# Transformer layer mixing sparse, differential and memory attention branches through gates

A Trainium2 kernel in Tile, and a series of changes to it. Each change is traced through the code, then its result is given.

The kernel normalises the input, transposes it into `H4` as high and low F32R halves, and multiplies it by weights staged through `wr` tiles into `w`, with three matmuls per product in `mm3`. Queries, keys, values, gates and memory projections go to DRAM tiles such as `qa_d`, `sg_d`, `tm_d`, `mk_d` and `mv_d`. The units of `unit_b` run under `manual_schedule` with gate matmuls from the generator `fill` pumped between their steps; `attn_a`, the remaining gates and the memory projections follow. Branches b and c are then combined, and `stage1` and `stage2` add branch a, project with `w_out` and apply the last layer norm. Tile's dependency tracking and the slots of each tag order the engines and the DMAs.

## The inputs

The reference program's inputs, by name, type and shape:

~~~text
x: float32 [1, 2048, 1024]
mem: float32 [1, 256, 1024]
ln_in_g: float32 [1024]
ln_in_b: float32 [1024]
w_in: float32 [1, 1024, 7592]
w_mem_kv: float32 [1, 1024, 1024]
diff_lambda: float32 [1, 4, 64]
diff_norm_g: float32 [1, 128]
w_proj_a: float32 [1, 512, 1024]
w_proj_b: float32 [1, 512, 1024]
w_proj_c: float32 [1, 512, 1024]
w_out: float32 [1, 1024, 1024]
ln_g: float32 [1, 1024]
ln_b: float32 [1, 1024]
~~~

## The kernel

This version passes the check below. Parts that the changes do not touch are left out, as marked.

~~~python
import math
from contextlib import ExitStack
import concourse.bass as bass
import concourse.tile as tile
from concourse import mybir
from concourse._compat import with_exitstack
from concourse.masks import make_identity
F32 = mybir.dt.float32
F32R = mybir.dt.float32r
BF16 = mybir.dt.bfloat16
F16 = mybir.dt.float16
I32 = mybir.dt.int32
AF = mybir.ActivationFunctionType
ALU = mybir.AluOpType
AX = mybir.AxisListType
PSUM = bass.MemoryType.PSUM
DRAM = bass.MemoryType.DRAM
S = 2048
D = 1024
NB = S // 128
NP = NB // 2
NQ = NB // 4
KT = D // 128
TOPK = 256
EPS = 1e-5
ALPHA = 2.0 ** 0.25
LAM_INIT = 0.8 - 0.6 * math.exp(0.0)
NEG = -1e30
LOW = -3e38
LAM_MAX = 1e24
PB = 6
EC = 1024
GV = 3
AHEAD = 1
EARLY = 4
WO = (1, 1)
YT = 8
YO = 1
APR = 2
GB = (4, 10)
FILL = (3.2, 0.08)
SQ_SCALE = 2.0 ** -80
SQ_LIM = 3.4028234663852886e38 * SQ_SCALE
C_AQ, C_AK, C_AV, C_AG = 0, 512, 576, 640
C_IQ, C_IK, C_IW = 1152, 1408, 1440
C_BQ, C_BK, C_BV, C_BG = 1448, 1960, 2472, 2984
C_CQ, C_CG, C_MG = 3496, 4008, 4520
IN_W = 7592
W_AI = 424
@with_exitstack
def tile_layer(ctx, tc, x, mem, ln_in_g, ln_in_b, w_in, w_mem_kv, diff_lambda, diff_norm_g,
               w_proj_a, w_proj_b, w_proj_c, w_out, ln_g, ln_b, rope, out):
    nc = tc.nc
    V, A, G, PE, SP = nc.vector, nc.scalar, nc.gpsimd, nc.tensor, nc.sync
    def rows(ap1d, n):
        return bass.AP(tensor=ap1d.tensor, offset=ap1d.offset, ap=[[0, 128], [1, n]])
    def split(H, L, src, eh, el):
        if eh is G:
            G.tensor_scalar(H, src, 1.0, 1.0, op0=ALU.mult, op1=ALU.mult)
        elif eh is A:
            A.copy(H, src)
        else:
            V.tensor_copy(H, src)
        el.tensor_tensor(L, src, H.bitcast(F32), op=ALU.subtract)
    def mm3(ps, lH, lL, rH, rL, start, stop):
        PE.matmul(ps, lH, rH, start=start, stop=False)
        PE.matmul(ps, lH, rL, start=False, stop=False)
        PE.matmul(ps, lL, rH, start=False, stop=stop)
    dr = ctx.enter_context(tc.tile_pool(name="dr", bufs=1, space=DRAM))
    def dram(name, shape, dt=F32):
        return dr.tile(shape, dt, name=name)
    ht_d = [dram(f"ht_d{p}", [128, 2, KT, 256]) for p in range(4)]
    h_d = [dram(f"h_d{b}", [128, D]) for b in range(NB)]
    qa_d = [[dram(f"qa_d{j}_{p}", [2, 256, 256]) for p in range(NP)] for j in range(2)]
    qi_d = [[dram(f"qi_d{j}_{p}", [2, 128, 256]) for p in range(NP)] for j in range(2)]
    ka_d = dram("ka_d", [128, S])
    va_d = dram("va_d", [128, NB, 128])
    ki_d = dram("ki_d", [128, S])
    iw_d = dram("iw_d", [128, NB, 8])
    bias_d = [dram(f"bias_d{b}", [128, (b + 1) * 128], BF16) for b in range(NB)]
    qb_d = [[dram(f"qb_d{j}_{p}", [2, 256, 256]) for p in range(NP)] for j in range(2)]
    kb_d = [[dram(f"kb_d{j}_{q}", [2, 256, 512]) for q in range(NQ)] for j in range(2)]
    vb_d = [[dram(f"vb_d{j}_{p}", [2, 128, 2, 256]) for p in range(NP)] for j in range(2)]
    mk_d = dram("mk_d", [128, 4, 2, 256])
    mv_d = dram("mv_d", [128, 2, 4, 2, 128])
    cq_d = [dram(f"cq_d{q}", [128, 4, 2, 512]) for q in range(NQ)]
    sg_d = [[dram(f"sg_d{r}_{q}", [128, 4, 512]) for q in range(NQ)] for r in range(3)]
    tm_d = [[dram(f"tm_d{r}_{q}", [128, KT, 512]) for q in range(NQ)] for r in range(3)]
    oa_d = [dram(f"oa_d{b}", [128, 512]) for b in range(NB)]
    ob_d = [dram(f"ob_d{b}", [128, 512]) for b in range(NB)]
    mg_d = [dram(f"mg_d{p}", [128, KT, 256]) for p in range(NP)]
    const = ctx.enter_context(tc.tile_pool(name="const", bufs=1))
    idf = const.tile([128, 128], F32, name="idf")
    make_identity(nc, idf)
    idr = const.tile([128, 128], F32R, name="idr")
    V.tensor_copy(idr, idf)
    diag = const.tile([128, 128], F32, name="diag")
    V.memset(diag, 0.0)
    V.memset(diag[0:64, 64:128], NEG)
    mhalf = const.tile([128, 1], F32, name="mhalf")
    V.memset(mhalf, -0.5)
    def rstd_of(pool, dst, var, mul):
        G.tensor_scalar(dst, var, mul, EPS, op0=ALU.mult, op1=ALU.add)
        G.tensor_tensor(dst, dst, mhalf, op=ALU.pow)
    def norm_stats(pool, src, n=2):
        st = pool.tile([128, 4, 6], F32, name="st")[:, :n]
        for i in range(n):
            V.bn_stats(st[:, i], src[:, D // n * i:D // n * (i + 1)])
        mv = pool.tile([128, 2], F32, name="mv")
        V.bn_aggr(mv, st)
        rs = pool.tile([128, 1], F32, name="rs")
        rstd_of(pool, rs, mv[:, 1:2], 1.0)
        return mv[:, 0:1], rs
    def rope_apply(pool, view, nh, half, c0, p):
        w = 2 * half
        r = rp[:, 2 * p:2 * p + 2]
        ct = r[:, :, None, c0:c0 + w].to_broadcast([128, 2, nh, w])
        sn = r[:, :, None, c0 + w:c0 + w + half].to_broadcast([128, 2, nh, half])
        sp = r[:, :, None, c0 + w + half:c0 + 2 * w].to_broadcast([128, 2, nh, half])
        t = pool.tile([128, 2, nh, w], F32, name="rt", tag="rt", bufs=2)
        last_rope[0] = G.tensor_tensor(t[:, :, :, :half], view[:, :, :, half:w], sn, op=ALU.mult).ins
        G.tensor_tensor(t[:, :, :, half:w], view[:, :, :, :half], sp, op=ALU.mult)
        G.tensor_tensor(view[:, :, :, :w], view[:, :, :, :w], ct, op=ALU.mult)
        G.tensor_tensor(view[:, :, :, :w], view[:, :, :, :w], t, op=ALU.add)
    def w_view(w, r0, nk, c0, n):
        return bass.AP(tensor=w.tensor, offset=w.offset + r0 * w.shape[-1] + c0,
                       ap=[[w.shape[-1], 128], [128 * w.shape[-1], nk], [1, n]])
    def pool(name, bufs, space=None, side="left"):
        kw = {} if space is None else {"space": space}
        return tc.alloc_tile_pool(name=name, bufs=bufs, side=side, reuse_waits="tile", **kw)
    hTp = pool("hTp", 1)
    H4 = hTp.tile([128, 2, 2, KT, 512], F32R, name="H4")
    early = [True]
    last_rope = [None]
    def hT_of(b):
        return H4[:, b // 4 % 2, :, :, 128 * (b % 4):128 * (b % 4 + 1)]
    dw = pool("dw", 2)
    p1 = pool("p1", 3)
    dp = pool("dp", 2)
# ... lines 140 to 144 left out
    rp = dp.tile([128, NB, 48], F32, name="rp", bufs=1)
    gin = dp.tile([128, D], F32, name="gin", bufs=1)
    bin_ = dp.tile([128, D], F32, name="bin", bufs=1)
    xin = {}
    def load_x(b, pl):
        xin[b] = pl.tile([128, D], F32, name="xt")
        SP.dma_start(xin[b], x[b * 128:(b + 1) * 128, :])
    load_x(0, xp)
    def part_hT(h, xt, i, bank, t0):
        psp, tag, nb = bank
        ps = psp.tile([128, 4, 128], F32, name="psT", tag=tag, bufs=nb)
        for c in range(4):
            PE.transpose(ps[:, c], xt[:, c * 128:(c + 1) * 128], idf)
        split(h[:, 0, 4 * i:4 * i + 4, t0:t0 + 128], h[:, 1, 4 * i:4 * i + 4, t0:t0 + 128], ps, A, V)
    def to_hT(h, xt, banks, t0=0):
        for i in range(2):
            part_hT(h, xt[:, 512 * i:512 * (i + 1)], i, banks[i % len(banks)], t0)
    def prologue(b, banks):
        xt = xin[b]
        mu, rs = norm_stats(p1, xt)
        if b < 8:
            nb = p1.tile([128, 1], F32, name="nb")
            G.tensor_scalar(nb, mu, rs, -1.0, op0=ALU.mult, op1=ALU.mult)
            A.activation(xt, xt, AF.Identity, bias=nb, scale=rs)
        else:
            V.tensor_scalar(xt, xt, mu, rs, op0=ALU.subtract, op1=ALU.mult)
        (V if b < GV else G).tensor_tensor(xt, xt, gin, op=ALU.mult)
        V.tensor_tensor(xt, xt, bin_, op=ALU.add)
        SP.dma_start(h_d[b], xt)
        to_hT(hT_of(b), xt, banks)
    def pair_of(p):
        return H4[:, p // 2 % 2, :, :, 256 * (p % 2):256 * (p % 2) + 256].bitcast(F32)
    def save_hT(p):
        SP.dma_start(ht_d[p], pair_of(p))
    def reload(p):
        SP.dma_start(pair_of(p), ht_d[p])
    def heads_out(o, groups, stores):
        n = len(groups)
        e = dp.tile([128, 2, n, 2, 128], F32R, name="de", bufs=4)
        pt = dq2.tile([128, n, 2, 128], F32, name="psT")
        for u, (c0, cn) in enumerate(groups):
            for i in range(2):
                PE.transpose(pt[:cn, u, i], o[:, i, c0:c0 + cn], idf)
        for u0, u1 in ((0, 2),) if groups[-1][1] == 128 else ((0, n - 1), (n - 1, n)):
            cn = groups[u0][1]
            with tc.high_priority():
                split(e[:cn, 0, u0:u1], e[:cn, 1, u0:u1], pt[:cn, u0:u1], A, V)
        ef = e.bitcast(F32)
        for dst, src in stores(ef):
            SP.dma_start(dst, src)
    def load_win(cols, eh=G, el=G, rpool=None):
        w = dw.tile([128, 2, KT, 256], F32R, name="w")
        n = sum(c for _, c in cols)
        for i in range(2):
            if rpool is None:
                raw = dw.tile([128, 4, 256], F32, name="wr", bufs=1)
            else:
                raw = rpool.tile([128, 4, 256], F32, name="wr")
            o0 = 0
            for c0, cn in cols:
                SP.dma_start(raw[:, :, o0:o0 + cn], w_view(w_in, i * 512, 4, c0, cn))
                o0 += cn
            split(w[:, 0, 4 * i:4 * i + 4, :n], w[:, 1, 4 * i:4 * i + 4, :n], raw[:, :, :n], eh, el)
        return w
    def dense(kind, half, cols, idx, w=None):
        n = sum(c for _, c in cols)
        if w is None:
            w = load_win(cols, A if early[0] else G)
        for p in range(4 * half, 4 * half + 4):
            ps = dqs.tile([128, 2, 256], F32, name="dps")
            for i in range(2):
                h = hT_of(2 * p + i)
                for k in range(KT):
                    mm3(ps[:, i, :n], h[:, 0, k], h[:, 1, k], w[:, 0, k, :n], w[:, 1, k, :n], k == 0, k == KT - 1)
            with tc.high_priority():
                emit(kind, idx, p, ps, n)
    def gate_steps(kind, half, c0, idx):
        w = load_win([(c0, 256)])
        for q in range(2 * half, 2 * half + 2):
            for g in range(2):
                c = slice(g * 128, (g + 1) * 128)
                ps = dqs.tile([128, 512], F32, name="dps")
                for k in range(KT):
                    mm3(ps, w[:, 0, k, c], w[:, 1, k, c], H4[:, q % 2, 0, k], H4[:, q % 2, 1, k], k == 0, k == KT - 1)
                    if k == KT - 1:
                        with tc.high_priority():
                            emit_gate(kind, idx, g, q, ps)
                    yield 0.69
    def dense_ai01(half):
        W = []
        for i in range(2):
            if half == 0 and i:
                w = xw.tile([128, 2, 4, W_AI], F32R, name="w1", bufs=1)
            else:
                w = dw.tile([128, 2, KT, 256], F32R, name="w")
                w = w.rearrange("p a k c -> p (a k c)")[:, :8 * W_AI].rearrange("p (a k c) -> p a k c", a=2, k=4)
            W.append(w)
            for c0, cols in ((0, [(C_AK, 128), (C_IQ, 128)]), (256, [(C_IQ + 128, W_AI - 256)])):
                n = sum(c for _, c in cols)
                raw = dw.tile([128, 4, 256], F32, name="wr", bufs=1)
                o0 = 0
                for a0, an in cols:
                    SP.dma_start(raw[:, :, o0:o0 + an], w_view(w_in, i * 512, 4, a0, an))
                    o0 += an
                split(w[:, 0, :, c0:c0 + n], w[:, 1, :, c0:c0 + n], raw[:, :, :n], A if half == 0 else G, G)
        for p in range(4 * half, 4 * half + 4):
            ps = [dqs.tile([128, 512], F32, name="dps") for _ in range(2)]
            for a in range(2):
                for i in range(2):
                    h = hT_of(2 * p + i)
                    for k in range(4):
                        kk = 4 * a + k
                        mm3(ps[i][:, :W_AI], h[:, 0, kk], h[:, 1, kk], W[a][:, 0, k], W[a][:, 1, k], kk == 0, kk == KT - 1)
            with tc.high_priority():
                o = [dw.tile([128, 2, 256], F32, name="do", bufs=3) for _ in range(2)]
# ... lines 260 to 265 left out
    def emit_gate(kind, idx, g, q, ps):
        if kind == "cq":
            for a in range(2):
                o = dw.tile([128, 512], F32R, name="do", bufs=3)
                if a == 0:
                    A.copy(o, ps)
                    H = o
                else:
                    V.tensor_tensor(o, ps, H.bitcast(F32), op=ALU.subtract)
                SP.dma_start(cq_d[q][:, 2 * idx + g, a], o.bitcast(F32))
            return
        r, j = idx
        o = dw.tile([128, 512], F32, name="do", bufs=3)
        A.activation(o, ps, AF.Tanh, scale=0.5)
        if kind == "sg":
            V.scalar_tensor_tensor(o, o, 1.0, ps, op0=ALU.add, op1=ALU.mult)
        SP.dma_start((sg_d if kind == "sg" else tm_d)[r][q][:, 2 * j + g], o)
    def emit(kind, idx, p, ps, n, o=None):
        if kind != "bv" and o is None:
            o = dw.tile([128, 2, 256], F32, name="do", bufs=3)
        if kind == "bv":
            v = dp.tile([128, 2, 2, 2, 128], F32R, name="de", bufs=4)
            with tc.high_priority():
                for i in range(2):
                    pv = ps[:, i].rearrange("p (h d) -> p h d", d=128)
                    split(v[:, :, i, 0], v[:, :, i, 1], pv, A, V)
            SP.dma_start(vb_d[idx][p].rearrange("h p i e -> p h (i e)"),
                         v.bitcast(F32).rearrange("p h i a d -> p h (i a d)"))
            return
        if ps is not None:
            with tc.high_priority():
                A.copy(o[:, :, :n], ps[:, :, :n])
        tok = slice(256 * p, 256 * p + 256)
        if kind in ("aq", "bq", "bk"):
            v = o.rearrange("p i (h d) -> p i h d", d=64)
            rope_apply(dp, v, 4, 8, 0, p)
            if kind == "bk":
                dst = kb_d[idx][p // 2][:, :, 256 * (p % 2):256 * (p % 2) + 256]
            else:
                dst = {"aq": qa_d, "bq": qb_d}[kind][idx][p]
            heads_out(o, [(0, 128), (128, 128)],
                      lambda e: [(dst.rearrange("a (u p) t -> p (a u) t", u=2), e.rearrange("p a u i t -> p (a u) (i t)"))])
        elif kind == "ai0":
            va = o[:, :, 64:128]
            vt = dp.tile([128, 2, 2, 64], F32R, name="vt", bufs=1)
            split(vt[:, :, 0], vt[:, :, 1], va, V, V)
            SP.dma_start(va_d[:, 2 * p:2 * p + 2], vt.bitcast(F32).rearrange("p i a d -> p i (a d)"))
            vk = o[:, :, 0:64].rearrange("p i (h d) -> p i h d", d=64)
# ... lines 314 to 319 left out
        else:
# ... lines 321 to 326 left out
            iwt = dp.tile([128, 2, 8], F32, name="iwt")
            V.tensor_scalar(iwt, o[:, :, 160:168], 1.0 / 16.0, None, op0=ALU.mult)
            SP.dma_start(iw_d[:, 2 * p:2 * p + 2], iwt)
    def dense_ai(half):
        for j in range(2):
            dense("aq", half, [(C_AQ + 256 * j, 256)], j, W0 if half == 0 and j == 0 else None)
        early[0] = False
        dense_ai01(half)
    def dense_b(half):
        for kind, c0 in (("bk", C_BK), ("bv", C_BV), ("bq", C_BQ)):
            for j in range(2):
                dense(kind, half, [(c0 + 256 * j, 256)], j)
    JOBS = [("cq", C_CQ + 256 * j, j) for j in range(2)]
    JOBS += [("sg", c0 + 256 * j, (r, j)) for r, c0 in ((1, C_BG), (2, C_CG), (0, C_AG)) for j in range(2)]
    JOBS += [("tm", C_MG + 1024 * r + 256 * j, (r, j)) for r in (1, 2, 0) for j in range(4)]
    def gates(half, jobs, between=()):
        between = list(between)
        for i, (kind, c0, idx) in enumerate(jobs):
            yield from gate_steps(kind, half, c0, idx)
            if between:
                between.pop(0)()
    def run(steps):
        for _ in steps:
            pass
    hm = []
    def mem_setup():
        hm.append(mp.tile([128, 2, KT, 256], F32R, name="hm"))
        for t in range(2):
            for i in range(2):
                xt = dw.tile([128, 512], F32, name="do", bufs=3)
                SP.dma_start(xt, mem[t * 128:(t + 1) * 128, 512 * i:512 * (i + 1)])
                part_hT(hm[0], xt, i, (dqs, "dps", 2), 128 * t)
    def dense_mem(j):
        w = dw.tile([128, 2, KT, 256], F32R, name="w")
        for i in range(2):
            raw = dw.tile([128, 4, 256], F32, name="wr", bufs=1)
            SP.dma_start(raw, w_view(w_mem_kv, i * 512, 4, 256 * j, 256))
            split(w[:, 0, 4 * i:4 * i + 4], w[:, 1, 4 * i:4 * i + 4], raw, G, G)
        ps = dqs.tile([128, 2, 256], F32, name="dps")
        for i in range(2):
            c = slice(i * 128, (i + 1) * 128)
            if j < 2:
                for k in range(KT):
                    mm3(ps[:, i], w[:, 0, k, c], w[:, 1, k, c], hm[0][:, 0, k], hm[0][:, 1, k], k == 0, k == KT - 1)
            else:
                for k in range(KT):
                    mm3(ps[:, i], hm[0][:, 0, k, c], hm[0][:, 1, k, c], w[:, 0, k], w[:, 1, k], k == 0, k == KT - 1)
        for i in range(2):
            o = dw.tile([128, 2, 256], F32R, name="do", bufs=3)
            if j < 2:
                split(o[:, 0], o[:, 1], ps[:, i], A, V)
                SP.dma_start(mk_d[:, 2 * j + i], o.bitcast(F32))
            else:
                h0 = 2 * (j - 2)
                ov = o.rearrange("p a (h d) -> p (a h d)", d=128).rearrange("p (h a d) -> p h a d", h=2, a=2)
                pv = ps[:, i].rearrange("p (h d) -> p h d", d=128)
                split(ov[:, :, 0], ov[:, :, 1], pv, A, V)
                SP.dma_start(mv_d[:, i, h0:h0 + 2].rearrange("p h a d -> p (h a d)"),
                             o.bitcast(F32).rearrange("p a c -> p (a c)"))
# ... lines 386 to 401 left out
    KI = {}
    def load_ki(half):
        for p in range(4 * half, 4 * half + 4):
            KI[p] = tk.tile([128, 256], F32R, name=f"KI{p}")
            SP.dma_start(KI[p].bitcast(F32), ki_d[:, p * 256:(p + 1) * 256])
    ones = tk.tile([128, 1], BF16, name="ones")
    V.memset(ones, 1.0)
    sgn = tk.tile([128, 14], I32, name="sgn")
    V.memset(sgn, -2 ** 31)
    def topk_group(blocks):
# ... lines 412 to 415 left out
        for b in sorted(blocks, reverse=True):
            L = (b + 1) * 128
            cost = {0: (L * 1.04 + 130), 1: L * 0.833 + 280}
            e = 0 if load[0] + cost[0] <= load[1] + cost[1] else 1
            load[e] += cost[e]
            on_act[b] = e
        sall = tk.tile([128, sum(b + 1 for b in blocks) * 128], F32, name="sall")
        off = 0
        for b in blocks:
            L = (b + 1) * 128
            s = sc[b] = sall[:, off:off + L]
            off += L
            QI = []
            for j in range(2):
                qi = tk.tile([128, 4, 128], F32R, name="qi", bufs=3)
# ... lines 431 to 434 left out
            iw = tk.tile([128, 8], F32, name="iw", bufs=2)
            SP.dma_start(iw, iw_d[:, b])
            unit = 0
            for h in range(8):
                for c0 in range(0, L, 512):
                    cn = min(512, L - c0)
                    ps = tq.tile([128, 512], F32, name="ips")
                    for e0 in range(0, cn, 256):
                        en = min(256, cn - e0)
                        PE.matmul(ps[:, e0:e0 + en], QI[h // 4][:, h % 4], KI[(c0 + e0) // 256][:, :en], start=True, stop=True)
                    if unit % 2 == 0:
                        rt = tk.tile([128, 2, 512], F32, name="ir", bufs=3)
# ... lines 447 to 455 left out
        def small(name, dt=F32):
            return tk.tile([128, 8], dt, name=name)[:, :n]
# ... lines 458 to 466 left out
        ja = tk.tile([128, S], BF16, name="ja", tag="ir", bufs=3)
        jd = tk.tile([128, S], BF16, name="jd", tag="ir", bufs=3)
        pf = tk.tile([128, S], F16, name="pf", tag="ir", bufs=3)
        def to_float(dst, u):
            V.tensor_scalar(flip, u, 31, -1, op0=ALU.arith_shift_right, op1=ALU.bitwise_xor)
            V.tensor_tensor(flip, flip, sgn[:, :n], op=ALU.bitwise_or)
            V.tensor_tensor(dst, u, flip, op=ALU.bitwise_xor)
        def count(i, b, t, op, dst):
            L = (b + 1) * 128
            V.tensor_scalar(jd[:, :L], sc[b], t.bitcast(F32)[:, i:i + 1], None, op0=op, op1=ALU.add,
                            accum_out=dst[:, i:i + 1])
        V.memset(thr, 0)
        for p in range(31, -1, -1):
# ... lines 480 to 484 left out
            for i, b in enumerate(blocks):
                L = (b + 1) * 128
# ... lines 487 to 515 left out
        for i, b in enumerate(blocks):
            L = (b + 1) * 128
# ... lines 518 to 544 left out
    gnb = const.tile([128, 1], F32, name="gnb")
    SP.dma_start(gnb, diff_norm_g.rearrange("(p o) -> p o", o=1))
    V.tensor_scalar(gnb, gnb, 0.5 * (1.0 - LAM_INIT), None, op0=ALU.mult)
    dl = p1.tile([128, 2, 2, 64], F32, name="dl", bufs=1)
    SP.dma_start(dl.rearrange("p a b c -> p (a b c)"), rows(diff_lambda, 256))
    dlp = p1.tile([128, 2, 64], F32, name="dlp", bufs=1)
    V.tensor_tensor(dlp, dl[:, :, 0, :], dl[:, :, 1, :], op=ALU.mult)
    ds2 = const.tile([128, 2], F32, name="ds2")
    V.tensor_reduce(ds2, dlp, axis=AX.X, op=ALU.add)
    de = const.tile([128, 2], F32, name="de")
    V.tensor_scalar(ds2, ds2, 87.0, None, op0=ALU.min)
    A.activation(de, ds2, AF.Exp)
    nlam = const.tile([128, 1], F32, name="nlam")
# ... lines 558 to 567 left out
    def logit_chunk(q, k, b, c0, P, acc, bias, third=False):
        L = (b + 1) * 128
        cn = min(512, L - c0)
        turn[0] += 1
        if third and turn[0] % 3 == 0:
            ps = bs.tile([128, 512], F32, name="lgx")
        else:
            ps = lgp.tile([128, 512], F32, name="lg")
# ... lines 576 to 587 left out
    def attn_logits(q, kt, b, P, mx, col, bias):
        L = (b + 1) * 128
        n = [0]
        def acc():
            n[0] += 1
            return mx[:, col, n[0] - 1:n[0]]
        for c0 in range(0, L, 512):
            logit_chunk(q, kt(c0, min(512, L - c0)), b, c0, P, acc, bias)
        return n[0]
    KG, VG = {}, {}
    def load_k(hd, g):
        kg = KG[hd, g] = bp.tile([128, 2, 512], F32R, name="kg", bufs=4)
        c = 2 * (hd % 2)
        for i in range(2):
            SP.dma_start(kg.bitcast(F32)[64 * i:64 * i + 64],
                         kb_d[hd // 2][g][i].rearrange("(c d) t -> d c t", d=64)[:, c:c + 2])
    def load_v(hd, g):
        vg = VG[hd, g] = bp.tile([128, 4, 256], F32R, name="vg", bufs=4)
        for i in range(2):
            SP.dma_start(vg.bitcast(F32)[:, 2 * i:2 * i + 2], vb_d[hd // 2][2 * g + i][hd % 2])
    Q = {}
    def load_q(hd, p):
        qp = Q[hd, p] = bp.tile([128, 2, 2, 256], F32R, name="bq")
        for a in range(2):
            c = 2 * (hd % 2)
            src = qb_d[hd // 2][p][a].rearrange("(c d) t -> d c t", d=64)[:, c:c + 2]
            for d in range(2):
                SP.dma_start(qp.bitcast(F32)[d * 64:(d + 1) * 64, :, a], src)
    class unit_b:
        def __init__(self, hd, b):
            self.hd, self.b = hd, b
            self.slots = 1 if b < 8 else 2
        def logits(self):
            hd, b = self.hd, self.b
            L = (b + 1) * 128
            if (hd, b // 2) not in Q:
                load_q(hd, b // 2)
            q = Q[hd, b // 2][:, :, :, (b % 2) * 128:(b % 2 + 1) * 128]
            mx = bp.tile([128, 2, 6], F32, name="mx", bufs=4)
            nm = bp.tile([128, 2], F32, name="nm", bufs=4)
            sm = self.sm = bp.tile([128, 2], F32, name="sm", bufs=5)
            if b < 8:
                both = bp.tile([128, 2, 1024], F32, name="P", bufs=PB)
            P = self.P = []
            for c in range(2):
                p = both[:, c] if b < 8 else bp.tile([128, S], F32, name="P", bufs=PB)
                P.append(p)
                n = [0]
                def acc():
                    n[0] += 1
                    return mx[:, c, n[0] - 1:n[0]]
                for c0 in range((L - 1) // 512 * 512, -1, -512):
                    logit_chunk((q[:, c, 0], q[:, c, 1]), KG[hd, c0 // 512][:, c, :min(512, L - c0)], b, c0, p, acc, None, True)
                    if c0 == 0:
                        V.tensor_reduce(nm[:, c:c + 1], mx[:, c, :n[0]], axis=AX.X, op=ALU.min)
                        A.activation(p[:, :L], p[:, :L], AF.Exp, bias=nm[:, c:c + 1], scale=-1.0,
                                     accum_out=sm[:, c:c + 1])
                    yield
            if b % 4 == 0 and hd < 3:
                load_k(hd + 1, b // 4)
        def mix(self):
            b, sm, P = self.b, self.sm, self.P
            L = (b + 1) * 128
            rc = self.rc = bp.tile([128, 2], F32, name="rc", bufs=5)
            V.reciprocal(rc, sm)
            cf = bp.tile([128, 1], F32, name="cf")
            V.scalar_tensor_tensor(cf, sm[:, 0:1], rc[:, 1:2], nlam, op0=ALU.mult, op1=ALU.mult)
            for c0 in range(0, L, 1024):
                c = slice(c0, min(L, c0 + 1024))
                V.scalar_tensor_tensor(P[0][:, c], P[1][:, c], cf, P[0][:, c], op0=ALU.mult, op1=ALU.add)
        def values(self):
            hd, b = self.hd, self.b
            P = self.P
            o_ps = self.o_ps = bs.tile([128, 2, 128], F32, name="ops")
            def av(k0, kn, pr):
                for i in range(kn):
                    v = VG[hd, (k0 + i) // 4][:, (k0 + i) % 4]
                    for a in range(2):
                        PE.matmul(o_ps.rearrange("p a d -> p (a d)"), pr[:, a, i], v,
                                  start=(k0 + i == 0 and a == 0), stop=(k0 + i == b and a == 1))
            before = None
            for k0 in range(0, b + 1, 4):
                kn = min(4, b + 1 - k0)
                pt = bs.tile([128, 4, 128], F32, name="pt", bufs=2)
                for i in range(kn):
                    PE.transpose(pt[:, i], P[0][:, (k0 + i) * 128:(k0 + i + 1) * 128], idf)
                pr = bp.tile([128, 2, 4, 128], F32R, name="pr")
                split(pr[:, 0, :kn], pr[:, 1, :kn], pt[:, :kn], A, V)
                yield
                if before is not None:
                    av(*before)
                    yield
# ... lines 680 to 683 left out
            self.oh = bp.tile([128, 128], F32, name="oh")
            A.copy(self.oh, o_ps[:, 1])
            yield
        def store(self):
            hd, b, oh = self.hd, self.b, self.oh
            o = bp.tile([128, 128], F32, name="o")
            V.tensor_tensor(o, self.o_ps[:, 0], oh, op=ALU.add)
            ss = bp.tile([128, 1], F32, name="ss")
            V.scalar_tensor_tensor(oh, o, SQ_SCALE, o, op0=ALU.mult, op1=ALU.mult, accum_out=ss)
            rs = bp.tile([128, 1], F32, name="rsb")
            kp = bp.tile([128, 1], F32, name="kp")
# ... lines 695 to 703 left out
    for p in range(4):
        with tc.high_priority():
            reload(p)
    run(gates(0, JOBS[:GB[0]]))
    fill = gates(0, JOBS[GB[0]:GB[0] + GB[1]])
    owed = [0.0]
    def pump(us):
        owed[0] += us
        while owed[0] > 0:
            t = next(fill, None)
            if t is None:
                return
            owed[0] -= t
    for g in range(3, -1, -1):
        load_k(0, g)
        load_v(0, g)
    units = [unit_b(hd, b) for hd in range(4) for b in range(NB - 1, -1, -1)]
    with tc.manual_schedule(engines={PE.engine}):
        for _ in units[0].logits():
            pump(0.5)
        units[0].mix()
        ahead = 1
        for i, u in enumerate(units):
# ... lines 727 to 734 left out
            j = 0
            nxt = units[i + 1] if i + 1 < len(units) else None
            for t, _ in enumerate(u.values()):
                pump(share / m)
                while (j + 1) * m <= (t + 1) * n:
                    next(lg)
                    j += 1
                if t == m // 2 and nxt is not None and nxt not in new:
                    nxt.mix()
            for _ in lg:
# ... lines 745 to 752 left out
    KA = apl.tile([128, S], F32R, name="KA2", bufs=1)
    SP.dma_start(KA.bitcast(F32), ka_d)
    VA = apl.tile([128, NB, 128], F32R, name="VA2", bufs=1)
    SP.dma_start(VA.bitcast(F32), va_d)
    def attn_a(b):
        L = (b + 1) * 128
        Q = []
        for j in range(2):
            q = apl.tile([128, 4, 2, 128], F32R, name="aq")
            Q.append(q)
            for a in range(2):
                src = qa_d[j][b // 2][a].rearrange("(c d) t -> d c t", d=64)[:, :, (b % 2) * 128:(b % 2 + 1) * 128]
                for d in range(2):
                    SP.dma_start(q.bitcast(F32)[d * 64:(d + 1) * 64, :, a], src)
        bias = None
        if b >= 2:
            bias = apl.tile([128, S], BF16, name="bias", bufs=1)
            SP.dma_start(bias[:, :L], bias_d[b])
        ne = -(-L // EC)
        sm = apl.tile([128, 8, ne], F32, name="asm")
        ss = apl.tile([128, 8], F32, name="ass")
        o = apl.tile([128, 8, 64], F32, name="ao", bufs=1)
        rc = apl.tile([128, 8], F32, name="arc")
        for h4 in range(2):
            os = apl.tile([128, 4, 128], F32, name="os")
            for h2 in range(2):
                mx = apl.tile([128, 2, 6], F32, name="amx")
                nm = apl.tile([128, 2], F32, name="anm")
                P = []
                for e in range(2):
                    hd = 4 * h4 + 2 * h2 + e
                    p = apl.tile([128, S], F32, name="AP", bufs=4)
                    P.append(p)
                    nch = attn_logits((Q[h4][:, hd % 4, 0], Q[h4][:, hd % 4, 1]), lambda c0, cn: KA[:, c0:c0 + cn], b, p, mx, e, bias)
                    V.tensor_reduce(nm[:, e:e + 1], mx[:, e, :nch], axis=AX.X, op=ALU.min)
                    for i, c0 in enumerate(range(0, L, EC)):
                        c1 = min(L, c0 + EC)
                        A.activation(p[:, c0:c1], p[:, c0:c1], AF.Exp, bias=nm[:, e:e + 1], scale=-1.0,
                                     accum_out=sm[:, hd, i:i + 1])
                o_ps = aps.tile([128, 2, 128], F32, name="aops", tag="ao")
                for k0 in range(0, b + 1, 2):
                    kn = min(2, b + 1 - k0)
                    pt = aps.tile([128, 2, 2, 128], F32, name="apt", bufs=2)
                    for i in range(kn):
                        for e in range(2):
                            PE.transpose(pt[:, i, e], P[e][:, (k0 + i) * 128:(k0 + i + 1) * 128], idf)
                    pr = apl.tile([128, 2, 2, 2, 128], F32R, name="apr", bufs=APR)
                    split(pr[:, 0, :kn], pr[:, 1, :kn], pt[:, :kn], A, V)
                    for i in range(kn):
                        for a in range(2):
                            PE.matmul(o_ps.rearrange("p a d -> p (a d)"), VA[:, k0 + i],
                                      pr[:, a, i].rearrange("p e q -> p (e q)"),
                                      start=(k0 + i == 0 and a == 0), stop=(k0 + i == b and a == 1))
                A.copy(os[:, 2 * h2:2 * h2 + 2], o_ps)
            ot = aps.tile([128, 4, 2, 64], F32, name="ot", tag="ao")
            for e in range(4):
                PE.transpose(ot[:, e].rearrange("p a d -> p (a d)"), os[:, e], idf)
            V.tensor_reduce(ss[:, 4 * h4:4 * h4 + 4], sm[:, 4 * h4:4 * h4 + 4], axis=AX.X, op=ALU.add)
            V.reciprocal(rc[:, 4 * h4:4 * h4 + 4], ss[:, 4 * h4:4 * h4 + 4])
            oo = o[:, 4 * h4:4 * h4 + 4]
            V.tensor_reduce(oo, ot.rearrange("p h a d -> p h d a"), axis=AX.X, op=ALU.add)
            V.tensor_tensor(oo, oo, rc[:, 4 * h4:4 * h4 + 4, None].to_broadcast([128, 4, 64]), op=ALU.mult)
        SP.dma_start(oa_d[b], o.rearrange("p h d -> p (h d)"))
    for b in [7, 0, 6, 1, 5, 2, 4, 3, 8, 9, 10, 11, 12, 13, 14, 15]:
        attn_a(b)
    run(fill)
    mp = pool("mp", 1)
    run(gates(0, JOBS[GB[0] + GB[1]:], [mem_setup] + [(lambda j=j: dense_mem(j)) for j in range(4)]))
    mp.release()
    dqs.release()
    dw.release()
    yp = pool("yp", 2)
    yw = pool("yw", YT)
    yq = pool("yq", 1, PSUM)
    def load_w(dst, raws, rname, w, k0, rbufs=None):
        out = []
        for k in range(4):
            t = dst[:, k]
            for n in range(2):
                c = slice(512 * n, 512 * n + 512)
                raw = raws.tile([128, 512], F32, name=rname, bufs=rbufs)
                SP.dma_start(raw, w_view(w, (k0 + k) * 128, 1, 512 * n, 512)[:, 0])
                split(t[:, 0, c], t[:, 1, c], raw, A, V)
            out.append(t)
        return out
    def gated(pool, psp, pname, o, s, r, b, oT):
        t = slice(128 * (b % 2), 128 * (b % 2) + 128)
        SP.dma_start(s, sg_d[r][b // 4][:, :, 128 * (b % 4):128 * (b % 4) + 128])
        ps = psp.tile([128, 4, 128], F32, name=pname, bufs=2 if pname == "cps" else 1)
        for c in range(4):
            PE.transpose(ps[:, c], o[:, c * 128:(c + 1) * 128], idf)
        with tc.high_priority():
            V.scalar_tensor_tensor(s, ps, gnb if r == 1 else 0.5, s, op0=ALU.mult, op1=ALU.mult)
            A.copy(oT[:, 0, :, t], s)
            G.tensor_tensor(oT[:, 1, :, t], s, oT[:, 0, :, t].bitcast(F32), op=ALU.subtract)
    def branch(psp, w, oT, u, t, bufs):
        y = psp.tile([128, 2, 256], F32, name="yps", bufs=bufs)
        for i in range(2):
            c = slice(256 * u + 128 * i, 256 * u + 128 * i + 128)
            for k in range(4):
                mm3(y[:, i], w[k][:, 0, c], w[k][:, 1, c], oT[:, 0, k], oT[:, 1, k], k == 0, k == 3)
        with tc.high_priority():
            V.scalar_tensor_tensor(t, t, 1.0, y, op0=ALU.add, op1=ALU.mult)
    HW = H4.rearrange("p q a k t -> p q (a k t)").rearrange("p q (k a c) -> p q k a c", k=4, a=2)
    wb = load_w(HW[:, 0], yw, "yt", w_proj_b, 0)
    wc = load_w(HW[:, 1], yw, "yt", w_proj_c, 0)
    mkT = yp.tile([128, 4, 2, 256], F32R, name="mkT", bufs=1)
    SP.dma_start(mkT.bitcast(F32), mk_d)
    mv = yp.tile([128, 2, 4, 2, 128], F32R, name="mv", bufs=1)
    SP.dma_start(mv.bitcast(F32), mv_d)
    CS = 128.0 ** -0.5
    def attn_c(b, oT):
        t0 = 128 * (b % 2)
        tok = slice(t0, t0 + 128)
        s = yp.tile([128, 4, 128], F32, name="ys")
        tok4 = slice(128 * (b % 4), 128 * (b % 4) + 128)
        SP.dma_start(s, sg_d[2][b // 4][:, :, tok4])
        mx = yp.tile([128, 4], F32, name="cmx")
        sm = yp.tile([128, 4], F32, name="csm")
        rc = yp.tile([128, 4], F32, name="crc")
        for g in range(2):
            cqT = yp.tile([128, 2, 2, 128], F32R, name="cqT")
            SP.dma_start(cqT.bitcast(F32), cq_d[b // 4][:, 2 * g:2 * g + 2, :, tok4])
            ps = yq.tile([128, 2, 256], F32, name="cps", bufs=2)
# ... lines 877 to 881 left out
            P = yp.tile([128, 2, 256], F32, name="cP")
# ... lines 883 to 890 left out
            pt = yq.tile([128, 2, 2, 128], F32, name="cps", bufs=2)
# ... lines 892 to 894 left out
            pr = yp.tile([128, 2, 2, 2, 128], F32R, name="cpr", bufs=1)
            split(pr[:, :, :, 0], pr[:, :, :, 1], pt, A, V)
            po = yq.tile([128, 2, 2, 128], F32, name="cps", bufs=2)
            for e in range(2):
# ... lines 899 to 903 left out
            oo = yp.tile([128, 2, 128], F32, name="co", tag="cP")
# ... lines 905 to 909 left out
    def gated_b(p, oT):
        for b in (2 * p, 2 * p + 1):
            o = yp.tile([128, 512], F32, name="yo", bufs=YO)
            SP.dma_start(o, ob_d[b])
            gated(yp, yq, "cps", o, yp.tile([128, 4, 128], F32, name="ys"), 1, b, oT)
    def gated_c(p, oT):
        for b in (2 * p, 2 * p + 1):
            attn_c(b, oT)
    for p in range(NP):
        T = []
        for r, w, mix in ((1, wb, gated_b), (2, wc, gated_c)):
            oT = yp.tile([128, 2, 4, 256], F32R, name="yoT")
            mix(p, oT)
            for u in range(4):
                t = yw.tile([128, 2, 256], F32, name="yt")
# ... lines 925 to 937 left out
    def stage1(p, acc):
        oT = fs.tile([128, 2, 4, 256], F32R, name="yoT")
        for b in (2 * p, 2 * p + 1):
            o = fs.tile([128, 512], F32, name="fo")
            SP.dma_start(o, oa_d[b])
            gated(fs, fqr, "gT", o, fs.tile([128, 4, 128], F32, name="ys", bufs=1), 0, b, oT)
        for u in range(4):
            t = fs.tile([128, 2, 256], F32, name="ft")
            SP.dma_start(t, tm_d[0][p // 2][:, 2 * u:2 * u + 2, 256 * (p % 2):256 * (p % 2) + 256])
            SP.dma_start(acc[u], mg_d[p][:, 2 * u:2 * u + 2])
            branch(fqr, wa, oT, u, t, 2)
            V.tensor_tensor(acc[u], acc[u], t, op=ALU.add)
    def accs(ap, bufs):
        return [ap.tile([128, 2, 256], F32, name="facc", bufs=bufs) for _ in range(4)]
    wo = []
    for p in range(EARLY):
# ... lines 954 to 957 left out
        if p == WO[0]:
            wo += load_w(HW[:, 1], fs, "facc", w_out, 0, 3)
        if p == WO[1]:
            wo += load_w(fw.tile([128, 4, 2, D], F32R, name="wo2"), fs, "facc", w_out, 4, 3)
# ... lines 962 to 966 left out
    gln = fp.tile([128, D], F32, name="gln", bufs=1)
    SP.dma_start(gln, rows(ln_g, D))
    bln = fp.tile([128, D], F32, name="bln", bufs=1)
    SP.dma_start(bln, rows(ln_b, D))
    MT = {}
    def ready(p):
        if p >= NP:
            return
        acc = accs(fp, 4)
        if p < EARLY:
            for u in range(4):
                SP.dma_start(acc[u], mg_d[p][:, 2 * u:2 * u + 2])
        else:
            stage1(p, acc)
        MT[p] = fp.tile([128, 2, KT, 256], F32R, name="fmT", bufs=AHEAD + 1)
        for u in range(4):
            H, L = (MT[p][:, a, 2 * u:2 * u + 2] for a in range(2))
            A.activation(H, acc[u], AF.Copy, scale=0.5)
            V.scalar_tensor_tensor(L, acc[u], 0.5, H.bitcast(F32), op0=ALU.mult, op1=ALU.subtract)
    def stage2(b):
        hh = fp.tile([128, D], F32, name="fh", bufs=3)
        SP.dma_start(hh, h_d[b])
        mT = MT[b // 2][:, :, :, 128 * (b % 2):128 * (b % 2) + 128]
        nz = 4 if b == NB - 1 else 2
        for n in range(nz):
            c = slice(n * (D // nz), (n + 1) * (D // nz))
            z = fq.tile([128, 512], F32, name="fz")[:, :D // nz]
            for k in range(KT):
                mm3(z, mT[:, 0, k], mT[:, 1, k], wo[k][:, 0, c], wo[k][:, 1, c], k == 0, k == KT - 1)
            V.scalar_tensor_tensor(hh[:, c], hh[:, c], ALPHA, z, op0=ALU.mult, op1=ALU.add)
        mu, rs = norm_stats(fp, hh, nz)
        if b < NB - 1:
            V.tensor_scalar(hh, hh, mu, rs, op0=ALU.subtract, op1=ALU.mult)
            G.tensor_tensor(hh, hh, gln, op=ALU.mult)
            V.tensor_tensor(hh, hh, bln, op=ALU.add)
            SP.dma_start(out[b * 128:(b + 1) * 128, :], hh)
            return
        for c in (slice(0, 512), slice(512, 1024)):
            V.scalar_tensor_tensor(hh[:, c], hh[:, c], mu, gln[:, c], op0=ALU.subtract, op1=ALU.mult)
            V.scalar_tensor_tensor(hh[:, c], hh[:, c], rs, bln[:, c], op0=ALU.mult, op1=ALU.add)
            SP.dma_start(out[b * 128:(b + 1) * 128, c], hh[:, c])
    for p in range(AHEAD):
        ready(p)
    for p in range(NP):
        ready(p + AHEAD)
        stage2(2 * p)
        stage2(2 * p + 1)
# ... lines 1014 to 1019 left out
_INS = ['x', 'mem', 'ln_in_g', 'ln_in_b', 'w_in', 'w_mem_kv', 'diff_lambda', 'diff_norm_g', 'w_proj_a', 'w_proj_b',
        'w_proj_c', 'w_out', 'ln_g', 'ln_b']
_OUT = (1, S, D)
def _rope_table():
# ... lines 1024 to 1027 left out
    for r in (16, 8):
        half = r // 2
        e = -np.arange(half, dtype=np.float32) * np.float32(2.0 / r)
        inv = np.power(np.float64(500000.0), e.astype(np.float64)).astype(np.float32)
        ang = (pos[:, None] * inv[None, :]).astype(np.float64)
# ... lines 1033 to 1036 left out
def kernel(**inputs):
# ... lines 1038 to 1043 left out
    arrays, args = {}, []
    shapes = {'x': (S, D), 'mem': (256, D), 'w_in': (D, IN_W), 'w_mem_kv': (D, D), 'diff_lambda': (256,),
              'diff_norm_g': (128,), 'w_proj_a': (512, D), 'w_proj_b': (512, D), 'w_proj_c': (512, D),
              'w_out': (D, D), 'ln_g': (D,), 'ln_b': (D,)}
    for name in _INS:
# ... lines 1049 to 1052 left out
        args.append(nc.dram_tensor(f"in_{name}_dram", a.shape, _mybir.dt.from_np(a.dtype), kind="ExternalInput").ap())
    a = _rope_table()
    arrays["in_rope_dram"] = a
    args.append(nc.dram_tensor("in_rope_dram", a.shape, _mybir.dt.from_np(a.dtype), kind="ExternalInput").ap())
    args.append(nc.dram_tensor("out_0_dram", (S, D), F32, kind="ExternalOutput").ap())
# ... lines 1058 to 1062 left out
~~~

## The check

Each version is built for the chip and then run in the instruction-level simulator with its race detector on. The run must end, and the outputs must be finite and agree with the reference within bounds. A version can fail by a data race (a PSUM bank conflict among them), a semaphore race, a deadlock, NaN or inf, wrong values, a read of memory that it has not written, or a refusal by the build. The simulator fills memory that was never written with NaN and refuses most reads of bytes that still belong to an earlier tile. Tile gives a tile its slot at its first write; tiles of one tag take their slots in the order in which the code first writes them, while other ready work may be reordered; a deadlock over slots is found when the kernel is built.

## Change 1, to the kernel above

~~~diff
--- before.py
+++ after.py
@@ -33,11 +33,13 @@
 GV = 3
 AHEAD = 1
 EARLY = 4
+PORD = list(range(NP - 1, -1, -1))
+LAST = 2 * PORD[-1] + 1
 WO = (1, 1)
 YT = 8
 YO = 1
 APR = 2
-GB = (4, 10)
+GB = (4, 12)
 FILL = (3.2, 0.08)
 SQ_SCALE = 2.0 ** -80
 SQ_LIM = 3.4028234663852886e38 * SQ_SCALE
@@ -195,16 +197,14 @@
     def load_win(cols, eh=G, el=G, rpool=None):
         w = dw.tile([128, 2, KT, 256], F32R, name="w")
         n = sum(c for _, c in cols)
-        for i in range(2):
-            if rpool is None:
-                raw = dw.tile([128, 4, 256], F32, name="wr", bufs=1)
-            else:
-                raw = rpool.tile([128, 4, 256], F32, name="wr")
+        m = 2 if rpool is None else 4
+        for i in range(0, KT, m):
+            raw = (rpool or dw).tile([128, m, 256], F32, name="wr", bufs=2)
             o0 = 0
             for c0, cn in cols:
-                SP.dma_start(raw[:, :, o0:o0 + cn], w_view(w_in, i * 512, 4, c0, cn))
+                SP.dma_start(raw[:, :, o0:o0 + cn], w_view(w_in, i * 128, m, c0, cn))
                 o0 += cn
-            split(w[:, 0, 4 * i:4 * i + 4, :n], w[:, 1, 4 * i:4 * i + 4, :n], raw[:, :, :n], eh, el)
+            split(w[:, 0, i:i + m, :n], w[:, 1, i:i + m, :n], raw[:, :, :n], eh, el)
         return w
     def dense(kind, half, cols, idx, w=None):
         n = sum(c for _, c in cols)
@@ -241,12 +241,13 @@
             W.append(w)
             for c0, cols in ((0, [(C_AK, 128), (C_IQ, 128)]), (256, [(C_IQ + 128, W_AI - 256)])):
                 n = sum(c for _, c in cols)
-                raw = dw.tile([128, 4, 256], F32, name="wr", bufs=1)
-                o0 = 0
-                for a0, an in cols:
-                    SP.dma_start(raw[:, :, o0:o0 + an], w_view(w_in, i * 512, 4, a0, an))
-                    o0 += an
-                split(w[:, 0, :, c0:c0 + n], w[:, 1, :, c0:c0 + n], raw[:, :, :n], A if half == 0 else G, G)
+                for k in (0, 2):
+                    raw = dw.tile([128, 2, 256], F32, name="wr", bufs=2)
+                    o0 = 0
+                    for a0, an in cols:
+                        SP.dma_start(raw[:, :, o0:o0 + an], w_view(w_in, i * 512 + k * 128, 2, a0, an))
+                        o0 += an
+                    split(w[:, 0, k:k + 2, c0:c0 + n], w[:, 1, k:k + 2, c0:c0 + n], raw[:, :, :n], A if half == 0 else G, G)
         for p in range(4 * half, 4 * half + 4):
             ps = [dqs.tile([128, 512], F32, name="dps") for _ in range(2)]
             for a in range(2):
@@ -345,6 +346,8 @@
             yield from gate_steps(kind, half, c0, idx)
             if between:
                 between.pop(0)()
+        for f in between:
+            f()
     def run(steps):
         for _ in steps:
             pass
@@ -359,9 +362,10 @@
     def dense_mem(j):
         w = dw.tile([128, 2, KT, 256], F32R, name="w")
         for i in range(2):
-            raw = dw.tile([128, 4, 256], F32, name="wr", bufs=1)
-            SP.dma_start(raw, w_view(w_mem_kv, i * 512, 4, 256 * j, 256))
-            split(w[:, 0, 4 * i:4 * i + 4], w[:, 1, 4 * i:4 * i + 4], raw, G, G)
+            for k in (4 * i, 4 * i + 2):
+                raw = dw.tile([128, 2, 256], F32, name="wr", bufs=2)
+                SP.dma_start(raw, w_view(w_mem_kv, k * 128, 2, 256 * j, 256))
+                split(w[:, 0, k:k + 2], w[:, 1, k:k + 2], raw, G, G)
         ps = dqs.tile([128, 2, 256], F32, name="dps")
         for i in range(2):
             c = slice(i * 128, (i + 1) * 128)
@@ -813,7 +817,7 @@
             V.tensor_reduce(oo, ot.rearrange("p h a d -> p h d a"), axis=AX.X, op=ALU.add)
             V.tensor_tensor(oo, oo, rc[:, 4 * h4:4 * h4 + 4, None].to_broadcast([128, 4, 64]), op=ALU.mult)
         SP.dma_start(oa_d[b], o.rearrange("p h d -> p (h d)"))
-    for b in [7, 0, 6, 1, 5, 2, 4, 3, 8, 9, 10, 11, 12, 13, 14, 15]:
+    for b in range(NB - 1, -1, -1):
         attn_a(b)
     run(fill)
     mp = pool("mp", 1)
@@ -950,14 +954,15 @@
     def accs(ap, bufs):
         return [ap.tile([128, 2, 256], F32, name="facc", bufs=bufs) for _ in range(4)]
     wo = []
-    for p in range(EARLY):
+    for i in range(EARLY):
+        p = PORD[i]
         acc = accs(fs, 3)
         stage1(p, acc)
         for u in range(4):
             SP.dma_start(mg_d[p][:, 2 * u:2 * u + 2], acc[u])
-        if p == WO[0]:
+        if i == WO[0]:
             wo += load_w(HW[:, 1], fs, "facc", w_out, 0, 3)
-        if p == WO[1]:
+        if i == WO[1]:
             wo += load_w(fw.tile([128, 4, 2, D], F32R, name="wo2"), fs, "facc", w_out, 4, 3)
     aps.release()
     lgp.release()
@@ -969,11 +974,12 @@
     bln = fp.tile([128, D], F32, name="bln", bufs=1)
     SP.dma_start(bln, rows(ln_b, D))
     MT = {}
-    def ready(p):
-        if p >= NP:
+    def ready(i):
+        if i >= NP:
             return
+        p = PORD[i]
         acc = accs(fp, 4)
-        if p < EARLY:
+        if i < EARLY:
             for u in range(4):
                 SP.dma_start(acc[u], mg_d[p][:, 2 * u:2 * u + 2])
         else:
@@ -987,7 +993,7 @@
         hh = fp.tile([128, D], F32, name="fh", bufs=3)
         SP.dma_start(hh, h_d[b])
         mT = MT[b // 2][:, :, :, 128 * (b % 2):128 * (b % 2) + 128]
-        nz = 4 if b == NB - 1 else 2
+        nz = 4 if b == LAST else 2
         for n in range(nz):
             c = slice(n * (D // nz), (n + 1) * (D // nz))
             z = fq.tile([128, 512], F32, name="fz")[:, :D // nz]
@@ -995,7 +1001,7 @@
                 mm3(z, mT[:, 0, k], mT[:, 1, k], wo[k][:, 0, c], wo[k][:, 1, c], k == 0, k == KT - 1)
             V.scalar_tensor_tensor(hh[:, c], hh[:, c], ALPHA, z, op0=ALU.mult, op1=ALU.add)
         mu, rs = norm_stats(fp, hh, nz)
-        if b < NB - 1:
+        if b != LAST:
             V.tensor_scalar(hh, hh, mu, rs, op0=ALU.subtract, op1=ALU.mult)
             G.tensor_tensor(hh, hh, gln, op=ALU.mult)
             V.tensor_tensor(hh, hh, bln, op=ALU.add)
@@ -1009,8 +1015,8 @@
         ready(p)
     for p in range(NP):
         ready(p + AHEAD)
-        stage2(2 * p)
-        stage2(2 * p + 1)
+        stage2(2 * PORD[p])
+        stage2(2 * PORD[p] + 1)
     fq.release()
     fp.release()
     fqr.release()
~~~

The change stages weights in smaller two-buffered `wr` tiles, moves two gate jobs into `fill`, runs leftover `between` calls after the jobs, and runs `attn_a` over the blocks, and the final stages over the block pairs, in descending order. Two things are to be checked: whether the `wr` chunks fill every row of each `w` without a slot deadlock, and whether `PORD` and `LAST` keep each `mg_d` and `MT` entry matched to its block.

`load_win` runs `for i in range(0, KT, m)`. With `m = 2`, i is 0, 2, 4, 6, and each `raw` starts at row `i * 128` and fills `w[:, 0, i:i + m, :n]` and its low half, so all 8 row blocks are covered. `dense_ai01` fills 4 blocks of each `w` with k = 0 and 2, and `dense_mem` fills 8 with `(4 * i, 4 * i + 2)`. A `wr` slot is freed by its `split`, which needs its own DMA and a `w` slot; the two `w` slots are freed by matmuls of earlier loads. No wait points forward.

`PORD` is 7 down to 0 and `LAST` is 1. The early loop writes `mg_d[PORD[i]]` for i 0 to 3, and `ready(i)` reads the same entries where `i < EARLY`. It files `MT[PORD[i]]`, which `stage2` reads as `MT[b // 2]`. Block 1 comes last and equals `LAST`.

The tail holds four jobs for five `between` entries. The loop `for f in between:` calls the fifth before `mp.release()`.

Verdict: it passes the check.

Result: the version passed the check.

## Change 2, on top of change 1

~~~diff
--- before.py
+++ after.py
@@ -723,8 +723,9 @@
         load_v(0, g)
     units = [unit_b(hd, b) for hd in range(4) for b in range(NB - 1, -1, -1)]
     with tc.manual_schedule(engines={PE.engine}):
+        pump(10.0)
         for _ in units[0].logits():
-            pump(0.5)
+            pump(1.0)
         units[0].mix()
         ahead = 1
         for i, u in enumerate(units):
~~~

The change adds `pump(10.0)` before the first unit's logits and doubles the pump after each of their steps, so more gate matmuls come earlier in the fixed PE order. Two things are to be checked: whether that PE order can complete with the slots of `w`, `wr`, `dps` and `do`, and whether `pump` and `run(fill)` together issue every `fill` job exactly once.

A gate job has 2 q times 2 g times `KT` = 32 steps of 0.69. `pump(10.0)` issues 15 of them, and eight calls of `pump(1.0)`, one for each chunk of block 15 in two halves, bring the total to 27. Those matmuls read `H4`, reloaded earlier, and a `w` whose slot was last read by `JOBS[2]`, already ahead in PE order. Its `wr` chunks wait for their own DMAs and GpSimd splits.

Each group's last matmul and its `emit_gate` are issued in the same `next`, so at most one unfinished group holds a `dps` slot between pumps. Its drain needs ScalarE, in an `sg` job VectorE too, and a `do` slot that an earlier store frees. None of this waits for a logits matmul, so the order completes.

`fill` is one generator over `JOBS[4:16]`. `next(fill, None)` resumes it where it stopped, and `run(fill)` takes whatever remains after `attn_a`; an exhausted generator yields nothing. Each of the 12 jobs is issued once.

Verdict: it passes the check.

Result: the version passed the check.

## Change 3, on top of change 2

~~~diff
--- before.py
+++ after.py
@@ -39,7 +39,7 @@
 YT = 8
 YO = 1
 APR = 2
-GB = (4, 12)
+GB = (4, 10)
 FILL = (3.2, 0.08)
 SQ_SCALE = 2.0 ** -80
 SQ_LIM = 3.4028234663852886e38 * SQ_SCALE
@@ -346,8 +346,6 @@
             yield from gate_steps(kind, half, c0, idx)
             if between:
                 between.pop(0)()
-        for f in between:
-            f()
     def run(steps):
         for _ in steps:
             pass
~~~

The change moves two gate jobs from `fill` to the tail call of `gates` and drops the loop that ran leftover `between` entries. Two things are to be checked: whether the tail has enough jobs to call `mem_setup` and every `dense_mem`, and whether the PE order under `manual_schedule` stays free of slot deadlock when the shorter `fill` runs out sooner.

`JOBS` has 20 entries, and `GB = (4, 10)` leaves `JOBS[14:]`, six jobs, for the tail call. `between` holds five entries: `mem_setup` and `dense_mem` for j = 0 to 3. The first five jobs pop one each, so `dense_mem(3)` runs after the fifth; after the sixth, `if between:` is false. Nothing is left for the dropped loop, and `mk_d` and `mv_d` are fully written in code order before `mkT` and `mv` load them.

`fill` is now `JOBS[4:14]`, ten jobs of 32 steps. When it is exhausted, `next(fill, None)` gives None and `pump` returns without issuing an instruction; the loop over `units` goes on with attention steps alone. Every group that was begun has its `emit_gate` issued with its last matmul, so no `dps` or `do` tile waits for a later pump. A job's `w` takes the slot of the job two earlier, whose matmuls stand earlier in PE order. All waits point backwards, and `run(fill)` then has either the remainder or nothing.

Verdict: it passes the check.

Result: the version passed the check.

## Change 4, on top of change 2

~~~diff
--- before.py
+++ after.py
@@ -346,8 +346,6 @@
             yield from gate_steps(kind, half, c0, idx)
             if between:
                 between.pop(0)()
-        for f in between:
-            f()
     def run(steps):
         for _ in steps:
             pass
~~~

The change drops the loop in `gates` that called entries of `between` remaining after the last job, leaving `GB` as it was. Two things are to be checked: whether the jobs after `fill` are enough to call `mem_setup` and every `dense_mem`, and whether all of `mk_d` and `mv_d` is written before `mkT` and `mv` are loaded from them.

`JOBS` has 2 + 6 + 12 = 20 entries, and `GB = (4, 12)` gives the tail call `JOBS[16:]`, four jobs. `between` holds five entries: `mem_setup`, then `dense_mem` for j = 0, 1, 2, 3. The one remaining call site is `between.pop(0)()`, run once per job. Four jobs use up `mem_setup` and j = 0, 1, 2. The generator ends with the lambda for j = 3 still in the list, and no line calls it.

`mk_d[:, 2 * j + i]` is written for j = 0, 1 and i = 0, 1, so its indices 0 to 3 are complete. For `mv_d`, j = 2 gives `h0 = 0` and stores heads 0 and 1 for both i. Heads 2 and 3 need `h0 = 2`, which only j = 3 yields, so half of `mv_d` has no writer.

`SP.dma_start(mv.bitcast(F32), mv_d)` reads the whole tile. Tile orders it after the stores that exist, and in the simulator the unwritten half holds NaN. A chip would hold no projected values there either.

Verdict: it produces NaN or inf.

Result: the version produced NaN or inf.

~~~text
NonfiniteError: mv_d_170 has 131072 nan elements, 50%
~~~
